# A change to a kernel

A Trainium2 kernel in raw Bass. Each change is traced through the code before it is run; then its result is given, and at the end why.

## The inputs

From the reference program:

~~~python
D_MODEL = 1024
BATCH = 1
SEQ = 256
DEPTH = 2
HEAD_DIM = 64
N_MIX_HEADS = D_MODEL // HEAD_DIM
A_Q_HEADS = N_MIX_HEADS // 2
A_KV_HEADS = 2
B_Q_HEADS = N_MIX_HEADS - A_Q_HEADS
B_KV_HEADS = 2
MIX_WIDTH = (A_Q_HEADS + B_Q_HEADS) * HEAD_DIM
QA_W = A_Q_HEADS * HEAD_DIM
KVA_W = A_KV_HEADS * HEAD_DIM
QB_W = B_Q_HEADS * HEAD_DIM
KVB_W = B_KV_HEADS * HEAD_DIM
IN_WIDTH = QA_W + 2 * KVA_W + QB_W + 2 * KVB_W
SPLITS = [QA_W, QA_W + KVA_W, QA_W + 2 * KVA_W, QA_W + 2 * KVA_W + QB_W,
          QA_W + 2 * KVA_W + QB_W + KVB_W]
BLOCK = 128
WINDOW = 128
GRID_W = 64
ROPE_THETA = 10000.0
ROPE_FREQS = HEAD_DIM // 4
PEER_HEADS = 8
PEER_NKEYS = 128
PEER_EXPERTS = PEER_NKEYS * PEER_NKEYS
PEER_DKEY = 256
PEER_TOPK = 16
PEER_CHUNK = 128
DEEPNORM_ALPHA = (2.0 * DEPTH) ** 0.25
DEEPNORM_BETA = (8.0 * DEPTH) ** -0.25
LN_EPS = 1e-5
RMS_EPS = 1e-6
NEG_INF = -1e30
DEPTH_2 = 1
CTX_LEN = 256
H_RET = 4
RET_DK = 128
RET_DV = 128
RET_W = H_RET * RET_DV
H_GDN = 4
def setup_inputs(seed=0):
    out = dict(first_inputs(seed))
    for name, value in second_inputs(seed + 1).items():
        if name != "x":
            out[name + "_2"] = value
    return out
def setup_inputs(seed=0):
    import zlib
    import numpy as np
    out = dict(_drawn_inputs(seed))
    spreads = {}
    factors = {'qn_g': 5.567,
     'kn_g': 4.302,
     'sink': 8.0,
     'gn_a_g': 3.649,
     'gn_b_g': 3.804,
     'norm_mix_post_2': 4.389,
     'norm_ffn_post_2': 6.248,
     'ret_gn_w_2': 5.081,
     'gdn_norm_w_2': 3.755}
    for name, (base, spread) in spreads.items():
        noise = np.random.default_rng([zlib.crc32(name.encode()), seed]).standard_normal(out[name].shape)
        drawn = base * np.exp(spread * noise) if base else spread * noise
        out[name] = jnp.asarray(drawn.astype(out[name].dtype))
    for name, factor in factors.items():
        out[name] = (out[name] * factor).astype(out[name].dtype)
    return out
~~~

## The kernel

This version passes the check below. Parts that the changes do not touch are left out, as marked.

~~~python
import concourse.bass as bass
from concourse import mybir
from contextlib import ExitStack
from itertools import chain
P = 128
ALU = mybir.AluOpType
ACT = mybir.ActivationFunctionType
F32 = mybir.dt.float32
U32 = mybir.dt.uint32
AX = mybir.AxisListType.X
T, D, NC_ = 256, 1024, 2
LAYERS = 2
# ... lines 13 to 32 left out
class Engine:
    def __init__(self, e, sem, at):
        self.e, self.sem, self.at, self.n, self.seen = e, sem, at, 0, {}
    def wait_ge(self, sem, value):
        if value and self.seen.get(sem.num, 0) < value:
            self.seen[sem.num] = value
            self.e.wait_ge(sem, value)
    def done(self, ins, *names):
        ins.then_inc(self.sem, 1)
        self.n += 1
        self.tell(*names)
# ... lines 44 to 61 left out
        self.done(self.e.scalar_tensor_tensor(out=o, in0=a, scalar=s, in1=b, op0=op0, op1=op1), *names)
# ... lines 63 to 76 left out
        self.done(self.e.max(out=o, in_=a), *names)
# ... lines 78 to 83 left out
        self.done(self.e.match_replace(out=o, in_to_replace=m, in_values=a, imm_value=x), *names)
# ... lines 85 to 126 left out
def run(*gens):
    for _ in together(*gens):
        pass
def advance(phases, n):
    for _ in range(n):
        next(phases, None)
GATHERS = 8
SUMS, OTHERS, MORE = ((0, 1), (2, 3)), (4, 5, 6, 7), (2, 3, 4, 5, 6, 7)
# ... lines 135 to 150 left out
def idle(n):
    for _ in range(n):
        yield
MOD_ASIDE = (4, 6, 8, 10)
BESIDE_WQ = ((2, 4, 3), (5, 6))
def padded(n, *gens):
    for _ in chain(*gens):
        n -= 1
        yield
    assert n >= 0
    yield from idle(n)
class Side:
    def __init__(self, x, ar, o, scratch, weights, rows, convs, convs2=(), convs3=()):
        def v(name, n, form, **k):
            return ar(o[name], 1024 * n).rearrange(form, **k)
        self.x, self.tag, self.T, self.weights = x, "x" if x else "ctx", scratch, weights
        self.row_blocks, self.conv_blocks, self.conv_blocks2, self.conv_blocks3 = rows, convs, convs2, convs3
        self.Rk, self.Rv = (v(n, 1, "p (c n) -> p c n", c=2) for n in ("Rk", "Rv"))
        n = 3 if x else 2
        self.GG = v("GG", n, "p (a c n) -> p a c n", a=n, c=2)
        self.GkT = v("GkT", 1, "p (k t) -> p k t", k=4)
        if x:
            self.Rq, self.Oret, self.Ogdn = (v(n, 1, "p (c n) -> p c n", c=2) for n in ("Rq", "Oret", "Ogdn"))
            self.RkT, self.RqT, self.GqT = (v(n, 1, "p (k t) -> p k t", k=4) for n in ("RkT", "RqT", "GqT"))
    def conv_scratch(self, lane):
# ... lines 176 to 189 stand in the diff
LAST_CHUNK = 6
PLACES = 13
PIECES = [[(t, part, i) for s in range(len(steps) + 1) for t, part in ((s, 0), (s, 1), (s - 1, 2))
           if 0 <= t < len(steps) for i in range(len(steps[t]))] for steps in WAVES]
PIECE_OF = [{x: n for n, x in enumerate(pieces)} for pieces in PIECES]
class MoeSide:
    def __init__(self, ar, modT, iu):
        two = lambda o, n: ar(o, n).rearrange("p (c n) -> p c n", c=2)
        self.Wt, self.sg, self.bi, self.Mk = (two(128 * i, 128) for i in range(4))
        self.g8, self.m8, self.kp = ar(512, 64), ar(576, 8), ar(584, 8)
        self.gsum, self.ssum, self.big = ar(592, 8), ar(600, 8), ar(608, 64)
        self.TW = ar(672, 256).rearrange("p (c e x) -> p c e x", c=2, x=2)
        self.RW, self.RWT, self.rkp = two(928, 256), two(1184, 256), two(1440, 128)
        self.Pm, self.key, self.order, self.rank, self.rev = (ar(1568 + 64 * i, 64) for i in range(5))
        self.ST = ar(1888, 128).rearrange("p (s x) -> p s x", x=2)
        self.ig, self.colm = ar(2016, 64), ar(2168, 1)
        self.OH = ar(2304, 2048).rearrange("p (c e s) -> p c e s", c=2, e=8)
        self.ysh = two(4352, 2048)
        self.xg = [ar(6400 + 1024 * i, 1024) for i in range(4)]
        self.XT, self.yb = ([ar(o + 1024 * i, 1024) for i in range(2)] for o in (10496, 12544))
        self.sgm, self.hid, self.hidT = ([ar(o + 256 * i, 256) for i in range(2)] for o in (14592, 15104, 15616))
        self.hsh = ar(15104, 512)
        self.spread = [ar(16128, 256), ar(0, 256)]
        self.sh2 = modT[:, 24:32]
        self.row_of = iu[:, 0:64]
        self.digits, self.expert = iu[:, 192:256], iu[:, 256:320]
def build(nc, d, out):
    import numpy as np
    ctx = ExitStack()
    with ctx:
# ... lines 220 to 224 left out
        s_pe, s_dve, s_act, s_pool, s_sp = (sem(f"{x}_done") for x in ("pe", "dve", "act", "pool", "sp"))
# ... lines 226 to 229 left out
        piece_sems = [[sem(f"piece{w}_{i}_loaded") for i in range(PLACES)] for w in range(2)]
        s_post = sem("post_loaded")
        xg_sems = [[sem(f"rows{w}_{i}_landed") for i in range(4)] for w in range(2)]
# ... lines 233 to 271 left out
        lanes = [[[sm(8) for _ in range(3)] for _ in range(2)] for _ in range(2)]
# ... lines 273 to 276 left out
        gsm = [[sm(4) for _ in range(3)] for _ in range(2)]
# ... lines 278 to 285 left out
        at = Counts()
# ... lines 287 to 349 left out
        def tensor_program(pe):
# ... lines 351 to 384 left out
            def heads_mm(b, pairs, *names):
                for hd in range(4):
                    sl = slice(hd * P, (hd + 1) * P)
                    ps = pairs(sl, hd)
                    for n, (l, r) in enumerate(ps):
# ... lines 390 to 506 left out
            def first_chunk(l):
# ... lines 508 to 515 left out
                if l == 0:
                    pe.wait_ge(*at("first consts"))
# ... lines 518 to 573 left out
            def second_chunk(l):
# ... lines 575 to 589 left out
                rows = out_rows(l, 1, MORE)
                next(rows)
                values(l, 0, 1, MORE)
                yield
                next(rows)
# ... lines 595 to 599 left out
                next(rows)
                yield
                next(rows)
# ... lines 603 to 605 left out
                for hf in range(2):
                    for i in (2 * hf, 2 * hf + 1):
# ... lines 608 to 611 left out
                        for _ in q:
# ... lines 613 to 630 left out
            def peer(l, background):
# ... lines 632 to 642 left out
                for n in range(256):
# ... lines 644 to 646 left out
                    advance(background, beside(l, n))
                for _ in background:
# ... lines 649 to 683 left out
            def conv_features(s, xT, kinds, lane, among, *ready, turns=None):
                cvv = s.conv_scratch(lane)[1].rearrange("p (m t) -> p m t", m=4)
                for a, name, area, f0 in kinds:
# ... lines 687 to 699 left out
                    for _ in range(3):
# ... lines 701 to 795 left out
            def context_rows():
                s = ctx_side
                xn = s.T(0, 4).rearrange("p (c n) -> p c n", c=2)
                for _ in range(3):
# ... lines 800 to 928 left out
            def moe():
# ... lines 930 to 947 left out
                for c in range(2):
                    b = fresh("rank", c)
                    if c == 1:
                        pe.mm(b[:, 0:64], C("ones"), m.Mk[:, 0, :], True, False)
                    pe.done(pe.mm(b[:, 0:64], C("up"), m.Mk[:, c, :], c == 0, True), ("ps", "rank", c))
# ... lines 953 to 958 left out
                def shared_down():
# ... lines 960 to 962 left out
                    for c in range(2):
                        for o in range(2):
                            b = fresh("sums", c, o, among=(1 + 2 * c + o,))
                            for f in range(2):
                                t = pe.mm(b[:, :], hv[:, f, c * P:(c + 1) * P],
                                          R(16, 2)[:, f * 1024 + o * 512:f * 1024 + o * 512 + 512], f == 0, False)
                    pe.done(t, ("used", "w_sh"))
                by_rank = [fresh("by rank", x) for x in range(2)]
                pe.wait_ge(*at("permutation"))
                for c in range(2):
                    pe.wait_ge(*at("out", "RWT", c))
                    for x in range(2):
                        part = slice(64 * x, 64 * x + 64)
                        t = pe.mm(by_rank[x][:, 64 * c:64 * c + 64], m.RWT[part, c, :], m.Pm[part, :])
                pe.done(t, ("ps", "by rank", 0), ("ps", "by rank", 1))
                shared_up(3)
                turning = (5, 6, 7)
                columns = fresh("columns", among=(0,))
                def one_hots(wave, chunk, places, columns, ranks, b):
                    pe.wait_ge(*at("onehot", wave, chunk))
                    for e, col, rs in zip(places, columns, ranks):
                        n = P // len(rs)
                        for x, r in enumerate(rs):
                            for c in range(2):
                                t = pe.mm(b[n * x:n * x + n, 2 * col:2 * col + 2], m.OH[:, c, e, n * x:n * x + n],
# ... lines 988 to 1000 stand in the diff
                def slots_again():
                    for k, rs in enumerate(AGAIN):
                        one_hots(1, k, [k % 8], [k], [rs], columns[:, SLOTS_AT[1][0]:])
                    pe.tell(("ps", "slots", 1, 0))
                def experts(wave, more):
                    steps = WAVES[wave]
                    def turn(s):
                        for k0 in (0, 4):
                            b = fresh("xT", wave, s, k0, among=turning)
                            pe.wait_ge(*at("rows", wave, s))
                            turn4(b, lambda k: m.xg[s % 4][:, k * P:(k + 1) * P], k0, "xT", wave, s, k0)
                    def up(s):
                        n, x = P // len(steps[s]), m.XT[s % 2]
                        b = fresh("up", wave, s, among=turning)
                        for k0 in (0, 4):
                            pe.wait_ge(*at("out", "xT", wave, s, k0))
                        for part in range(2):
                            for i in range(len(steps[s])):
                                pe.wait_ge(*at("loaded", "piece", wave, s, part, i))
                            for k in range(4 * part, 4 * part + 4):
                                for i in range(len(steps[s])):
                                    t = pe.mm(b[n * i:n * i + n, :], x[:, k * P + n * i:k * P + n * i + n],
                                              piece(wave, s, part, i)[:, (k % 4) * 512:(k % 4) * 512 + 512], k == 0, k == 7)
                            pe.done(t, ("used", "piece", wave, s, part))
                        pe.tell(("ps", "up", wave, s))
                    def turn_hidden(s):
                        pe.wait_ge(*at("hidden", wave, s))
                        if s >= 1:
                            pe.wait_ge(*at("out", "hT", wave, s - 1))
                        for f in range(2):
                            t = pe.tr(columns[:, f * P:(f + 1) * P], m.hid[s % 2][:, f * P:(f + 1) * P], ident)
                        pe.done(t, ("ps", "hT", wave, s))
                    def down(s):
                        n, x = P // len(steps[s]), m.hidT[s % 2]
                        for i in range(len(steps[s])):
                            pe.wait_ge(*at("loaded", "piece", wave, s, 2, i))
                        pe.wait_ge(*at("out", "hT", wave, s))
                        for o in range(2):
                            b = fresh("down", wave, s, o, among=turning)
                            for f in range(2):
                                for i in range(len(steps[s])):
                                    w = piece(wave, s, 2, i)
                                    t = pe.mm(b[n * i:n * i + n, :], x[:, f * P + n * i:f * P + n * i + n],
                                              w[:, f * 1024 + o * 512:f * 1024 + o * 512 + 512], f == 0, f == 1)
                            pe.done(t, ("ps", "down", wave, s, o))
                        pe.tell(("used", "piece", wave, s, 2))
                    def add(s):
# ... lines 1048 to 1056 stand in the diff
                        if s < len(steps):
                            up(s)
                        next(more, None)
                        if s + 1 < len(steps):
                            turn(s + 1)
                        if s >= 1:
                            down(s - 1)
                        if s < len(steps):
                            turn_hidden(s)
# ... lines 1066 to 1072 stand in the diff
                experts(0, more)
                pe.tell(("first wave",))
                pe.wait_ge(*at("first wave"))
                first, seen = pe.n, dict(pe.seen)
                with pe.e.If(over > 0):
                    slots_again()
                    experts(1, iter(()))
                with pe.e.Else():
                    pe.e.sem_inc(pe.sem, pe.n - first)
                pe.seen = seen
                pe.tell(("ps", "sums", 0), ("ps", "sums", 1))
            for l in range(LAYERS):
                first_chunk(l)
                if l:
                    peer(l, chain(second_chunk(l), context_states()))
                else:
                    peer(l, chain(second_chunk(l), padded(
                        len(CONTEXT_AT), context_rows(),
                        conv_features(ctx_side, hcT, ctx_side.conv_blocks, 0, OTHERS)), next_rows(1)))
            second()
        def vector_program(v):
            def take(o, *name):
                v.wait_ge(*at("ps", *name))
                v.cp(o, tile_of(*name)[:, :], ("out", *name))
# ... lines 1097 to 1120 left out
            def layer_norm(s, chunks, g, b, names):
                for _ in layer_norm_parts(s, chunks, g, b, names):
                    pass
            def layer_norm_parts(s, chunks, g, b, names):
                sums, q, r = st["sum"], st["ss"], st["rs"]
                for c in chunks:
                    if s == 0:
                        v.wait_ge(*at("loaded", "x", c))
                    v.red(sums[:, c:c + 1], h[:, c, :])
                yield
                for c in chunks:
                    v.ts(sums[:, c:c + 1], sums[:, c:c + 1], -1.0 / D, None, ALU.mult, None)
                    v.ts(h[:, c, :], h[:, c, :], sums[:, c:c + 1], None, ALU.add, None, ("cent", s, c))
# ... lines 1134 to 1147 left out
            def biases(c):
                S = powers_at(1, c)
                dist, mask = C("dist")[:, c * 256:(c + 1) * 256], C("mask")[:, c * 256:(c + 1) * 256]
                for u, hd in enumerate(HEADS):
# ... lines 1152 to 1266 left out
            def second_chunk(l):
# ... lines 1268 to 1304 left out
                for _ in norm:
# ... lines 1306 to 1308 left out
            def next_rows(l):
# ... lines 1310 to 1318 left out
                for _ in k:
# ... lines 1320 to 1324 left out
                for _ in q:
# ... lines 1326 to 1341 left out
            def peer(l, background):
# ... lines 1343 to 1348 left out
                def route(q, first=0, number=4):
                    c, hf = UNITS[q]
                    sc = SC[:, 1024 * hf:1024 * hf + 1024]
                    part = slice(256 * first, 256 * (first + number))
                    for j in (2 * hf + first // 2, 2 * hf + (first + number - 1) // 2):
                        v.wait_ge(*at("out", "s", l, c, j))
                    sc, other = sc[:, part], SC2[:, part]
                    k1, k2 = (slice(w * first, w * (first + number)) for w in (32, 16))
# ... lines 1357 to 1368 left out
                    to = slice(64 * q + 16 * first, 64 * q + 16 * (first + number))
                    t3 = heads(tv[:, k2], number)
                    v.tt(heads(gs[:, to], number), t3, t3[:, :, 0:1].to_broadcast([P, number, 16]), ALU.subtract,
                         ("g", l, q, first))
# ... lines 1373 to 1384 left out
                    v.cp(idx_u[:, to], x1[:, k2], ("idx", l, q, first))
                    yield
                def weights(q, first=0, number=4):
                    g = gs[:, 64 * q + 16 * first:64 * q + 16 * (first + number)]
                    v.wait_ge(*at("exp g", l, q, first))
                    s = s8[:, first:first + number]
                    v.red(s, heads(g, number))
                    v.recip(s, s)
                    v.tt(heads(g, number), heads(g, number), bc(s, 2, 16), ALU.mult, ("weights", l, q, first))
# ... lines 1394 to 1410 left out
                for _ in route(0, 0, 2):
                    pass
                second_half = route(0, 2, 2)
                first = finish(0)
                for n in range(256):
# ... lines 1416 to 1420 left out
                    if n == HALF_PIECES:
                        for _ in second_half:
# ... lines 1423 to 1433 left out
                    if n in NORM_AT:
                        next(first)
                    advance(background, beside(l, n))
                for _ in background:
                    pass
                for _ in finish(1):
# ... lines 1440 to 1497 left out
            def conv_features(s, kinds, lane):
# ... lines 1499 to 1503 left out
                for a, name, area, f0 in kinds:
                    for _ in range(3):
# ... lines 1506 to 1628 left out
                v.tt(S, S, tile_of(*g, "S")[:, :], ALU.add, ("out", *g, "S"))
# ... lines 1630 to 1656 left out
                v.tt(S, S, tile_of(*g, "S")[:, :], ALU.add, ("out", *g, "S"))
# ... lines 1658 to 1836 left out
            def gate_rows(tag, gate, gb, scr, w):
# ... lines 1838 to 1844 left out
                v.tt(gb, gb, w, ALU.mult, (tag, "gated"))
            def ffn_gate():
                v.wait_ge(*at("used", "onehot", 0, LAST_CHUNK))
                yield from gate_rows("ffn", modT[:, 40:48], hT_sb[:, D:2 * D], ar(2304, 512), hT_sb[:, 0:D])
            def moe():
# ... lines 1850 to 1866 left out
                v.cp(m.rank, m.digits)
                v.ts(m.rank, m.rank, -1.0, 63.0, ALU.mult, ALU.add)
                v.cp(m.expert, m.rank, ("order",))
                shares(1)
                for c in range(2):
                    v.wait_ge(*at("ps", "rank", c))
                    v.stt(m.RW[:, c, 0:64], m.Mk[:, c, :], -1000.0, tile_of("rank", c)[:, 0:64], ALU.mult, ALU.add,
                          ("out", "rank", c))
                    v.ts(m.RW[:, c, 0:64], m.RW[:, c, 0:64], 1000.0, None, ALU.add, None, ("RW", c))
                v.ts(m.Pm, m.rank, m.colm, None, ALU.is_equal, None, ("permutation",))
                for i, (rank, n) in enumerate(CAPACITIES):
                    v.ts(m.ssum[:, i:i + 1], m.order[:, rank:rank + 1], 64.0 * (n + 1), None, ALU.is_ge, None)
                for i in (1, 2):
                    v.tt(m.ssum[:, 0:1], m.ssum[:, 0:1], m.ssum[:, i:i + 1], ALU.max)
                v.cp(flag[:, 0:1], m.ssum[:, 0:1], ("over",))
                v.wait_ge(*at("ps", "by rank", 0))
                bt = [tile_of("by rank", x)[:, 0:128].rearrange("p (c e) -> p c e", c=2) for x in range(2)]
                v.cp(m.rkp, bt[0], ("out", "by rank", 0))
                v.cp(m.TW[:, :, :, 1], bt[1], ("out", "by rank", 1))
                def one_hots(chunk, first, by):
                    if chunk > 1:
                        v.wait_ge(*at("used", "onehot", 0, chunk - 2))
                    size = P // by
                    for c in range(2):
                        o = m.OH[:, c, 4 * (chunk % 2):4 * (chunk % 2) + 4, :].rearrange("p e (x s) -> p (e x) s", x=by)
                        v.tt(o, bc(C("iota")[:, 0:size], 1, 4 * by), bc(m.rkp[:, c, first:first + 4 * by], 2, size),
                             ALU.is_equal, ("onehot", 0, chunk))
                def rows(wave, g, o, n):
                    part, at0 = slice(o, o + n), SLOTS_AT[wave][g]
                    v.wait_ge(*at("ps", "slots", wave, g))
                    v.cp(m.ST[:, part], tile_of("columns")[:, at0:at0 + 2 * n].rearrange("p (e x) -> p e x", x=2))
                    x, ig = m.ST[:, part, 0], m.ig[:, part]
                    v.ts(ig, x, 0.0, 1000.0, ALU.is_equal, ALU.mult)
# ... lines 1900 to 1914 stand in the diff
                        v.wait_ge(*(at("used", "onehot", 1, k - 8) if k > 7 else at("used", "onehot", 0, LAST_CHUNK)))
                        by = len(rs)
                        for c in range(2):
                            o = m.OH[:, c, k % 8, :].rearrange("p (x s) -> p x s", x=by)
                            v.tt(o, bc(C("iota")[:, first:first + P // by], 1, by),
                                 bc(m.rkp[:, c, rs[0]:rs[0] + by], 2, P // by), ALU.is_equal, ("onehot", 1, k))
                    rows(1, 0, 0, 41)
                def experts(wave, more):
                    steps = WAVES[wave]
                    def turn(s):
                        v.wait_ge(*at("ps", "xT", wave, s, 0))
                        if s >= 2:
                            v.wait_ge(*at("ps", "up", wave, s - 2))
                        for j in range(4):
                            v.ts(m.XT[s % 2][:, j * P:(j + 1) * P], tile_of("xT", wave, s, 0)[:, j * P:(j + 1) * P],
                                 gs2[:, j:j + 1], m.sh2[:, j:j + 1], ALU.mult, ALU.add, ("out", "xT", wave, s, 0), chain=False)
                    def up(s):
                        g, hd = m.sgm[s % 2], m.hid[s % 2]
                        ps = tile_of("up", wave, s)
                        v.wait_ge(*at("up sigmoid", wave, s))
                        v.tt(g, g, ps[:, 0:256], ALU.mult)
                        if s >= 2:
                            v.wait_ge(*at("ps", "hT", wave, s - 2))
                        v.tt(hd, g, ps[:, 256:512], ALU.mult, ("out", "up", wave, s), ("hidden", wave, s))
                    def turn_hidden(s):
                        v.wait_ge(*at("ps", "hT", wave, s))
                        if s >= 2:
                            v.wait_ge(*at("ps", "down", wave, s - 2, 1))
                        v.cp(m.hidT[s % 2], tile_of("hT", wave, s)[:, 0:256], ("out", "hT", wave, s))
                    def down(s):
                        v.wait_ge(*at("ps", "down", wave, s, 0))
                        if s >= 2:
                            v.wait_ge(*at("added", wave, s - 2))
                        v.cp(m.yb[s % 2][:, 0:512], tile_of("down", wave, s, 0)[:, :], ("out", "down", wave, s, 0))
                    def spread(s):
                        if s >= 2:
                            v.wait_ge(*at("added", wave, s - 2))
                        v.ts(m.spread[s % 2], C("iota")[:, 0:256], m.ig[:, s:s + 1], m.ST[:, s, 1:2],
                             ALU.is_equal, ALU.mult, ("spread", wave, s))
                    turn(0)
                    for s in range(len(steps) + 1):
                        if s < len(steps):
                            up(s)
                        next(more, None)
                        if s + 1 < len(steps):
                            turn(s + 1)
                        if s >= 1:
                            down(s - 1)
                        if s < len(steps):
# ... lines 1964 to 1979 stand in the diff
                    v.e.sem_inc(v.sem, v.n - first)
                v.seen = seen
                for c in range(2):
                    v.wait_ge(*at("ffn", "sq", c))
                    v.tt(st["ss"][:, 2 * c:2 * c + 1], st["ss"][:, 2 * c:2 * c + 1], st["ss"][:, 2 * c + 1:2 * c + 2], ALU.add)
                    v.ts(st["rs"][:, c:c + 1], st["ss"][:, 2 * c:2 * c + 1], 1.0 / D, 1e-6, ALU.mult, ALU.add,
                         ("ffn", "var", c))
                for c in range(2):
                    v.wait_ge(*at("ffn", "rstd", c))
                    for o in range(2):
                        half = slice(512 * o, 512 * o + 512)
                        v.stt(m.ysh[:, c, half], tile_of("sums", c, o)[:, :], st["rs"][:, c:c + 1], ffn_gated[:, half],
                              ALU.mult, ALU.mult, ("out", "sums", c, o))
                    v.tt(h[:, c, :], h[:, c, :], m.ysh[:, c, :], ALU.add, ("ffn", "h", c))
            run(*(norm_of(0, c) for c in range(2)))
            v.tell(("used", "ln0", 0))
            v.wait_ge(*at("consts"))
            for l in range(LAYERS):
                first_chunk(l)
                if l:
                    peer(l, chain(second_chunk(l), context_states()))
                else:
                    peer(l, chain(second_chunk(l), padded(
# ... lines 2003 to 2005 left out
        def scalar_program(a):
# ... lines 2007 to 2173 left out
            def peer(l, background):
                def exp_of(q, first=0, number=4):
                    g = gs[:, 64 * q + 16 * first:64 * q + 16 * (first + number)]
                    a.wait_ge(*at("g", l, q, first))
                    a.act(g, g, ACT.Exp, ("exp g", l, q, first))
# ... lines 2179 to 2188 left out
                for n in range(256):
# ... lines 2190 to 2196 left out
                    advance(background, beside(l, n))
                for _ in background:
# ... lines 2199 to 2207 left out
            def row_features(s):
                for name, i, _ in s.row_blocks:
# ... lines 2210 to 2229 left out
            def conv_features(s, kinds, lane):
                raw, cv, _ = s.conv_scratch(lane)
                rw = raw.rearrange("p (m t) -> p m t", m=4)
                last = None
                for kind, name, area, f0 in kinds:
                    for _ in range(3):
# ... lines 2236 to 2242 left out
                    for _ in range(2):
# ... lines 2244 to 2314 left out
            def ret_chunk(s, dr, c, qe, *before):
                g = (s.tag, "ret", dr, c)
                if s.x:
# ... lines 2318 to 2322 left out
                    for _ in range(3 if dr == 0 else 1):
# ... lines 2324 to 2431 left out
            def moe():
# ... lines 2433 to 2440 left out
                def experts(wave):
                    steps = WAVES[wave]
# ... lines 2443 to 2445 left out
                            a.wait_ge(*at("ps", "up", wave, s - 2))
                        for j in range(4):
                            k = 4 + j
                            a.act(m.XT[s % 2][:, k * P:(k + 1) * P], tile_of("xT", wave, s, 4)[:, j * P:(j + 1) * P],
                                  ACT.Identity, ("out", "xT", wave, s, 4), chain=False,
                                  bias=m.sh2[:, k:k + 1], scale=gs2[:, k:k + 1])
                    def up(s):
                        if s >= 2:
                            a.wait_ge(*at("hidden", wave, s - 2))
                        a.wait_ge(*at("ps", "up", wave, s))
                        a.act(m.sgm[s % 2], tile_of("up", wave, s)[:, 0:256], ACT.Sigmoid, ("up sigmoid", wave, s))
                    def down(s):
                        a.wait_ge(*at("ps", "down", wave, s, 1))
                        if s >= 2:
                            a.wait_ge(*at("added", wave, s - 2))
                        a.cp(m.yb[s % 2][:, 512:1024], tile_of("down", wave, s, 1)[:, :], ("out", "down", wave, s, 1))
                    turn(0)
                    for s in range(len(steps) + 1):
                        if s < len(steps):
                            up(s)
                        if s + 1 < len(steps):
                            turn(s + 1)
                        if s >= 1:
                            down(s - 1)
# ... lines 2470 to 2485 stand in the diff
            for c in range(2):
                squares(0, c, ar(0, 1024))
            for l in range(LAYERS):
                first_chunk(l)
                if l:
                    peer(l, chain(second_chunk(l), context_states()))
                else:
                    peer(l, chain(second_chunk(l), padded(
                        len(CONTEXT_AT), context_rows(),
                        conv_features(ctx_side, ctx_side.conv_blocks, 0)), next_rows(1)))
            second()
        def gpsimd_program(g):
            mhalf = C("mhalf")
            def rsqrt(x, after, *name):
                g.wait_ge(*at(*after))
                g.tt(x, x, mhalf[:, 0:x.shape[-1]], ALU.pow, name)
            def rsqrt_by_chunk(x, tag):
                for c in range(2):
                    rsqrt(x[:, c:c + 1], (tag, "var", c), tag, "rstd", c)
            def rope(l, part, c):
                n = 2 if part == "k" else 8
                x, r, tmp = (KV[:, c, 384:512], rot_k[c], rope_k) if part == "k" else (raw_q[:, c, 0:512], rot_q, rope_q)
                rsqrt(asm[f"rs{c}"][:, 8:10] if part == "k" else asm[f"rs{c}"][:, 0:8], ("rope var", l, part, c),
# ... lines 2509 to 2545 left out
            def peer(l, background):
# ... lines 2547 to 2563 left out
                for n in range(256 + 5):
# ... lines 2565 to 2568 left out
                    if n >= 5:
                        advance(background, beside(l, n - 5))
                for _ in background:
# ... lines 2572 to 2589 left out
            def conv_features(s, kinds, lane):
                for a, name, area, f0 in kinds:
                    for _ in range(6):
# ... lines 2593 to 2599 left out
            def gdn_chunk(s, dr, c, TT):
# ... lines 2601 to 2607 left out
                for _ in range(3):
# ... lines 2609 to 2616 left out
                for _ in range(3):
                    yield
            def context_rows():
# ... lines 2620 to 2623 left out
                for _ in range(3):
# ... lines 2625 to 2639 left out
                    chain(idle(5), conv_features(s, s.conv_blocks3, 2)))
                lane_b = R(0, 7)
                def gdn_lane(dr, TT):
                    for c in ((0, 1) if dr == 0 else (1, 0)):
                        yield from gdn_chunk(s, dr, c, TT)
                def out_factors(kind):
                    for c in range(2):
                        rsqrt(asm[f"mr{c}"][:, 4 * kind:4 * kind + 4], ("y var", kind, c), "y rstd", kind, c)
                def ret_rows():
                    yield from idle(17)
                    out_factors(0)
                run(gdn_lane(0, [s.T(i) for i in range(13)]),
                    gdn_lane(1, [lane_b[:, 512 * i:512 * (i + 1)] for i in range(13)]), ret_rows())
                out_factors(1)
                for c in range(2):
                    for tag in ("mix", "h2"):
                        rsqrt(st["rs"][:, c:c + 1], (tag, "var", c), tag, "rstd", c)
                moe()
            def moe():
                m = moe_side
                g.wait_ge(*at("h2", 1))
                g.done(g.e.memset(ar(6400, 4096), 0.0))
                def experts(wave):
                    steps = WAVES[wave]
# ... lines 2664 to 2670 stand in the diff
                                               bounds_check=T - 1, oob_is_err=False).then_inc(xg_sems[wave][s % 4], 16)
                        at.put(("rows", wave, s), xg_sems[wave][s % 4], 16 * (s // 4 + 1))
                    g.wait_ge(g.sem, g.n)
                    for s in range(len(steps)):
                        fetch(s)
# ... lines 2676 to 2684 stand in the diff
            g.wait_ge(*at("first consts"))
            for c in range(2):
                rsqrt(st["rs"][:, c:c + 1], ("var", 0, c), "rstd", 0, c)
            g.wait_ge(*at("consts"))
            for l in range(LAYERS):
                first_chunk(l)
                if l:
                    peer(l, chain(second_chunk(l), context_states()))
                else:
                    peer(l, chain(second_chunk(l), padded(
                        len(CONTEXT_AT), context_rows(),
                        conv_features(ctx_side, ctx_side.conv_blocks, 0)), next_rows(1)))
            second()
        def sync_program(sp):
            def load(o, src, sem, *names, after=()):
                for name in after:
                    sp.wait_ge(*at(*name))
                sp.e.dma_start(o, src).then_inc(sem, 16)
                counts[sem.num] = counts.get(sem.num, 0) + 16
                for name in names:
                    at.put(name, sem, counts[sem.num])
            def block(i, k, src, *names, after=(), sems=ring_sems):
                load(R(i, k)[:, 0:src.shape[-1]], src, sems[i], *names, after=after)
            def row(i, r, *names, after=()):
                block(i, 1, d["rows"][r:r + 1, :].to_broadcast([P, D]), *names, after=after)
# ... lines 2710 to 2722 left out
            def norm_rows(r, name, l, after):
                for x, tile in enumerate((norm_g, norm_b)):
                    load(tile, d["rows"][r + x:r + x + 1, :].to_broadcast([P, D]), s_rows[x], ("loaded", name, l, x), after=after)
            counts = {}
            for c in range(2):
                load(h[:, c, :], d["x"][c * P:(c + 1) * P, :], s_x0[c], ("loaded", "x", c))
                if c == 0:
                    load(cst[:, 0:144], d["consts"][:, 0:144], s_cst[0], ("first consts",))
# ... lines 2731 to 2739 left out
            for l in range(LAYERS):
# ... lines 2741 to 2765 left out
                else:
                    load(ctx_rows, rows_of(d["ctx"]), s_ctx, ("loaded", "ctx"), after=[("used", "wq", 0, 3, 1)])
                    for i, (name, before) in enumerate((("Rk", ("used", "keys", 0)), ("Rv", ("used", "ctx", "Rk")),
# ... lines 2769 to 2786 left out
            for n, j in enumerate(GATE_ORDER):
# ... lines 2788 to 2792 left out
            block(19, 1, d["w_router"], ("loaded", "router"))
            block(0, 4, d["w_o2"][1], ("loaded", "w_o2", 1), after=[("used", "merge", 0, 1)])
            block(12, 4, d["w_gu_sh"], ("loaded", "w_sh gate"), after=[("used", "merge", 1, 1)])
            block(16, 2, d["w_down_sh"], ("loaded", "w_sh"))
            block(18, 1, d["router_bias"].to_broadcast([P, 64]), ("loaded", "router bias"), after=[("mix", "gated")])
            m = moe_side
            for c in range(2):
                sp.wait_ge(*at("h2", c))
            load(rows_of(x_tab), ar(16384, 2048).rearrange("p (c n) -> p c n", c=2), s_x, ("x stored",))
            def weights(wave, before):
                sp.wait_ge(*at("order"))
                e = {}
                for n, (s, part, i) in enumerate(PIECES[wave]):
                    rank = WAVES[wave][s][i]
                    if wave == 0 and n == 20:
                        load(hT_sb[:, 0:D], d["rows"][12:13, :].to_broadcast([P, D]), s_post, ("loaded", "ffn", "post"),
                             after=[("ps", "shared", 1)])
                    if part == 0:
                        e[rank] = sp.e.value_load(m.expert[0:1, rank:rank + 1], min_val=0, max_val=63) if at.known else 0
                    src = d["w_down"][bass.ds(e.pop(rank), 1), :, :] if part == 2 else \
                        d["w_gu"][bass.ds(e[rank], 1), :, 2048 * part:2048 * part + 2048]
                    old = [("used", "piece", wave, *PIECES[wave][n - PLACES][0:2])] if n >= PLACES else before(n)
                    load(piece(wave, s, part, i), src.rearrange("a p n -> (a p) n"), piece_sems[wave][n % PLACES],
                         ("loaded", "piece", wave, s, part, i), after=old)
# ... lines 2817 to 2826 stand in the diff
                load(out[c * P:(c + 1) * P, :], h[:, c, :], s_out, ("stored",), after=[("ffn", "h", c)])
            sp.wait_ge(*at("stored"))
        stand_in = StandIn()
        tensor_program(Tensor(stand_in, s_pe, at, banks, where))
        vector_program(Vector(stand_in, s_dve, at))
        scalar_program(Scalar(stand_in, s_act, at))
        gpsimd_program(Gpsimd(stand_in, s_pool, at))
        sync_program(Engine(stand_in, s_sp, at))
        at.known = True
        block = ctx.enter_context(nc.Block())
        @block.sync
        def _(e):
            sync_program(Engine(e, s_sp, at))
        @block.gpsimd
        def _(e):
            gpsimd_program(Gpsimd(e, s_pool, at))
        @block.scalar
        def _(e):
            scalar_program(Scalar(e, s_act, at))
        @block.vector
        def _(e):
            vector_program(Vector(e, s_dve, at))
        @block.tensor
        def _(e):
# ... lines 2851 to 2889 left out
    at, o = {}, 0
    for k, v in t.items():
        at[k] = (o, v.shape[1])
        o += v.shape[1]
    return at, o, np.ascontiguousarray(np.concatenate([v.astype(f) for v in t.values()], 1))
# ... lines 2895 to 2904 left out
def arrays_of(i):
# ... lines 2906 to 2908 left out
    rows = [a["ln_in_g"], a["ln_in_b"]]
    for l in range(LAYERS):
        rows += [a["ln1_g"][l], a["ln1_b"][l], a["ln2_g"][l], a["ln2_b"][l]]
    rows += [np.concatenate([a["ret_gn_w_2"][0], a["gdn_norm_w_2"][0]]), a["norm_mix_post_2"][0],
             a["norm_ffn_post_2"][0]]
    r["rows"] = np.stack(rows)
# ... lines 2915 to 2968 left out
~~~

## The check

Each version is built for the chip and then run in the instruction-level simulator with its race detector on. The run must end, and the outputs must be finite and agree with the reference within bounds. A version can fail by a data race, a semaphore race, a deadlock, NaN or inf, wrong values, a read of memory that it has not written, or a refusal by the build. The simulator fills memory that was never written with NaN and refuses most reads of bytes that still belong to an earlier tile.

## Change 1, to the kernel above

~~~diff
--- before.py
+++ after.py
@@ -176,14 +176,14 @@
         if lane == 2:
             return self.Oret.rearrange("p c n -> p (c n)"), self.Ogdn.rearrange("p c n -> p (c n)"), self.T(5)
         return self.T(8 * lane, 2), self.T(8 * lane + 2, 2), self.T(8 * lane + 4)
+GROUPS = ((0, ((2, 24),)), (4, ((1, 0), (2, 8), (4, 32))), (16, ((1, 4), (2, 16), (4, 48))))
 def expert_steps():
-    r = []
-    for i in range(8):
-        r += [(8 + 2 * i, 9 + 2 * i), tuple(range(32 + 4 * i, 36 + 4 * i)), (i,)]
-    return r + [(24 + 2 * i, 25 + 2 * i) for i in range(4)]
+    return [tuple(range(rank + by * i, rank + by * i + by)) for _, kinds in GROUPS for i in range(4) for by, rank in kinds]
+def group_of(s):
+    return max(g for g, (first, _) in enumerate(GROUPS) if s >= first)
 STEPS = expert_steps()
 CAPACITIES = ((0, 128), (8, 64), (32, 32))
-SLOTS_AT = ((256, 280, 304), (312,))
+SLOTS_AT = ((256, 264, 288), (312,))
 AGAIN = [(r,) for r in range(32)] + [(8, 9)] + [tuple(range(32 + 4 * i, 36 + 4 * i)) for i in range(8)]
 AGAIN_FROM = [128] * 8 + [64] * 24 + [192] + [32] * 8
 WAVES = (STEPS, AGAIN)
@@ -988,13 +988,14 @@
                                           m.TW[:, c, r, :], c == 0, c == 1)
                     pe.done(t, ("used", "onehot", wave, chunk))
                 def slots():
-                    for g in range(3):
-                        by = 3 if g < 2 else 1
+                    chunk = 0
+                    for g, (first, kinds) in enumerate(GROUPS):
+                        by = len(kinds)
                         for k in range(by):
-                            chunk = 3 * g + k
                             places = range(4 * (chunk % 2), 4 * (chunk % 2) + 4)
-                            one_hots(0, chunk, places, range(k, 4 * by, by), STEPS[12 * g + k:12 * g + 4 * by:by],
+                            one_hots(0, chunk, places, range(k, 4 * by, by), STEPS[first + k:first + 4 * by:by],
                                      columns[:, SLOTS_AT[0][g]:])
+                            chunk += 1
                             yield
                         pe.tell(("ps", "slots", 0, g))
                         yield
@@ -1048,9 +1049,12 @@
                         pe.wait_ge(*at("spread", wave, s))
                         for o in range(2):
                             pe.wait_ge(*at("out", "down", wave, s, o))
-                            for c in range(2):
+                        for c in range(2):
+                            for o in range(2):
                                 t = pe.mm(tile_of("sums", c, o)[:, :], m.spread[s % 2][:, c * P:(c + 1) * P],
                                           m.yb[s % 2][:, o * 512:o * 512 + 512], False, s == len(steps) - 1)
+                            if c == 0 and s == len(steps) - 1:
+                                pe.done(t, ("first sums", wave))
                         pe.done(t, ("added", wave, s))
                     turn(0)
                     for s in range(len(steps) + 1):
@@ -1066,7 +1070,7 @@
                         if s >= 1:
                             add(s - 1)
                 more = chain(slots(), idle(7), gate_rows("ffn", ar(2304, 1024), turning))
-                advance(more, 4)
+                advance(more, 3)
                 shared_down()
                 pe.wait_ge(*at("over"))
                 over = pe.e.value_load(flag[0:1, 0:1], min_val=0, max_val=1)
@@ -1900,15 +1904,13 @@
                     v.stt(ig, x, -1.0, ig, ALU.add, ALU.add)
                     v.cp(m.row_of[:, part], ig, ("slots", wave, g))
                 def slots():
-                    for g in range(3):
-                        one_hots(3 * g, 8 + 8 * g, 2)
-                        yield
-                        if g < 2:
-                            one_hots(3 * g + 1, 32 + 16 * g, 4)
+                    chunk = 0
+                    for g, (first, kinds) in enumerate(GROUPS):
+                        for by, rank in kinds:
+                            one_hots(chunk, rank, by)
+                            chunk += 1
                             yield
-                            one_hots(3 * g + 2, 4 * g, 1)
-                            yield
-                        rows(0, g, 12 * g, 12 if g < 2 else 4)
+                        rows(0, g, first, 4 * len(kinds))
                         yield
                 def slots_again():
                     for k, (rs, first) in enumerate(zip(AGAIN, AGAIN_FROM)):
@@ -1964,16 +1966,17 @@
                             turn_hidden(s)
                             spread(s)
                 more = chain(slots(), idle(6), ffn_gate())
-                advance(more, 4)
+                advance(more, 3)
                 v.wait_ge(*at("out", "shared", 1))
                 v.tt(m.hsh, m.ysh[:, 0, 0:512], m.ysh[:, 0, 512:1024], ALU.mult)
                 v.tt(m.hsh, m.hsh, m.ysh[:, 1, 0:512], ALU.mult, ("hidden", "shared"))
                 v.wait_ge(*at("over"))
                 over = v.e.value_load(flag[0:1, 0:1], min_val=0, max_val=1)
                 experts(0, more)
-                v.wait_ge(*at("first wave"))
+                v.wait_ge(v.sem, v.n)
                 first, seen = v.n, dict(v.seen)
                 with v.e.If(over > 0):
+                    v.wait_ge(*at("first wave"))
                     slots_again()
                     experts(1, iter(()))
                 with v.e.Else():
@@ -2470,16 +2473,21 @@
                 a.wait_ge(*at("over"))
                 over = a.e.value_load(flag[0:1, 0:1], min_val=0, max_val=1)
                 experts(0)
-                a.wait_ge(*at("first wave"))
+                a.wait_ge(*at("ffn", "gated"))
+                a.wait_ge(a.sem, a.n)
                 first, seen = a.n, dict(a.seen)
                 with a.e.If(over > 0):
+                    a.wait_ge(*at("first wave"))
                     experts(1)
+                    for c in range(2):
+                        a.wait_ge(*at("ps", "sums", c))
                 with a.e.Else():
                     a.e.sem_inc(a.sem, a.n - first)
+                    a.wait_ge(*at("first sums", 0))
                 a.seen = seen
-                a.wait_ge(*at("ffn", "gated"))
                 for c in range(2):
-                    a.wait_ge(*at("ps", "sums", c))
+                    if c:
+                        a.wait_ge(*at("first wave"))
                     for o in range(2):
                         a.act(ar(12544 + 1024 * c + 512 * o, 512), tile_of("sums", c, o)[:, :], ACT.Square,
                               ("ffn", "sq", c), accum_out=st["ss"][:, 2 * c + o:2 * c + o + 1])
@@ -2664,7 +2672,7 @@
                     index = lambda table, n: bass.IndirectOffsetOnAxis(ap=table[:, n:n + 1], axis=0)
                     def fetch(s):
                         g.wait_ge(*at("x stored"))
-                        g.wait_ge(*at("slots", wave, 0 if wave else s // 12))
+                        g.wait_ge(*at("slots", wave, 0 if wave else group_of(s)))
                         if s >= 4:
                             g.wait_ge(*at("ps", "xT", wave, s - 4, 4))
                         g.e.indirect_dma_start(out=m.xg[s % 4], out_offset=None, in_=x_tab, in_offset=index(m.row_of, s),
@@ -2676,9 +2684,9 @@
                 experts(0)
                 g.wait_ge(*at("over"))
                 over = g.e.value_load(flag[0:1, 0:1], min_val=0, max_val=1)
-                g.wait_ge(*at("first wave"))
                 seen = dict(g.seen)
                 with g.e.If(over > 0):
+                    g.wait_ge(*at("first wave"))
                     experts(1)
                 g.seen = seen
                 rsqrt_by_chunk(st["rs"], "ffn")
@@ -2817,10 +2825,10 @@
             weights(0, lambda n: [("used", "mo", 1)] if n < 6 else
                     [("ps", "shared", 1)] if n < 8 else [("used", "w_sh"), ("used", "router bias")] if n < 10 else [("x stored",)])
             sp.wait_ge(*at("over"))
-            sp.wait_ge(*at("first wave"))
             over = sp.e.value_load(flag[0:1, 0:1], min_val=0, max_val=1)
             seen = dict(sp.seen)
             with sp.e.If(over > 0):
+                sp.wait_ge(*at("first wave"))
                 weights(1, lambda n: [])
             sp.seen = seen
             for c in range(2):
~~~

### Trace

**1. The hunks in order.**
- GROUPS, expert_steps, group_of, SLOTS_AT: new step order; column ranges of the `columns` bank (bank 0).
- PE slots(): chunk numbering and STEPS slices follow GROUPS.
- PE add(): loops swapped to c outer, o inner; new name `("first sums", wave)` after c = 0 of the last step.
- PE advance 4 becomes 3.
- Vector slots(): the same regrouping, with rows(0, g, first, 4 * len(kinds)). Vector advance 4 becomes 3.
- Vector: "first wave" wait moves into the If; a wait on its own semaphore is added.
- Scalar: "first wave" wait moves into the If; "gated" and own-semaphore waits come before it; "ps sums" waits sit in the If, "first sums" in the Else; "first wave" before c = 1.
- GpSimd: fetch uses group_of; "first wave" moves into the If.
- Sync: "first wave" moves into the If.

**2. Step order and columns.** Group 0 gives steps 0–3: (24,25) … (30,31). Group 1 gives steps 4–15: (0,), (8,9), (32..35), …, (3,), (14,15), (44..47). Group 2 gives steps 16–27, from (4,), (16,17), (48..51). That makes 28 steps covering 64 ranks once. The columns are 256+8=264, 264+24=288, 288+24=312, so wave 1 at 312 with 41*2=82 ends at 394 of 512. No overlap with `hT` at 0..255.

**3. Do PE and Vector agree on chunks?** PE has chunk 0 in group 0, chunks 1–3 with `STEPS[4+k:16:3]`, and chunks 4–6 with `STEPS[16+k:28:3]`. Vector's `one_hots(chunk, rank, by)` compares ranks rank..rank+4*by-1; for chunk 2 that is 8..15, and PE's slice [5:16:3] is (8,9),(10,11),(12,13),(14,15). The last chunk is 6 = LAST_CHUNK. rows writes ST and ig at 0..3, 4..15 and 16..27. Consistent.

**4. Phases after advance 3.** Both sides make chunk 0, the slots of group 0, then chunk 1. Next, s=0 makes chunk 2, s=1 chunk 3, s=2 the group 1 rows, s=3..5 chunks 4..6, s=6 the group 2 rows. fetch(4) needs group 1; PE turn(4) comes in iteration 3, after Vector's iteration 2 is able to finish, and fetch(16) is far behind s=6. Vector's chunk 4 waits for use of chunk 2, done at PE's s=0. No cycle.

**5. Can PE write the `columns` bank while Vector's rows() reads it?** PE chunk 1 waits for `("onehot", 0, 1)`, which Vector increments after rows(0, 0) in its strict FIFO. At s=2 rows(0, 1) reads after up(2), and PE's turn_hidden(2) waits for hidden 2, which precedes that read. PE first does down(1), with its second bank drawn from the three `turning` banks. With a rotation the tiles up(2), xT(3,0), xT(3,4), down(1,0), down(1,1) put down(1,1) where xT(3,0) was, emptied by Vector's turn(3), after rows. The body of `fresh` is left out, so the rotation is not confirmed by a printed line; no fault is claimed here.

**6. Weight ring.** There are 192 pieces and 13 places. Piece n waits for the group of piece n-13, and a group has at most 4 pieces, so all of that group lies before n. The first places' `before(n)` depends on n only. No hang. At s with four experts after two, six values of `e` are alive, as in the old order 2, 4, 1.

**7. Gate rows.** They start one iteration later: PE at s=14, Vector at s=13, with 29 iterations in all. Their yield count is left out, so this stays undecided.

**8. The swapped add().** The banks are 1+2c+o. c = 0 writes banks 1 and 2, c = 1 banks 3 and 4. The groups were started in shared_down with f == 0, and all adds pass False, so loop order does not matter. "first sums" is counted after banks 1 and 2 are final. The last step is 27, reading yb[1] at 13568; Scalar's c = 0 squares write 12544..13567, yb[0], last read by add(26). The intended split is sound if Scalar really waits.

**9. Does Scalar really wait on the Else path?** The printed helper is:
`if value and self.seen.get(sem.num, 0) < value:` followed by `self.seen[sem.num] = value`.
A wait is emitted only when its value exceeds the recorded one. Scalar saves `first, seen = a.n, dict(a.seen)`. It then traces the If body: `a.wait_ge(*at("first wave"))`, `experts(1)`, and `a.wait_ge(*at("ps", "sums", c))`. All these raise `a.seen` for the PE semaphore up to PE's count at the end of wave 1. Restoration, `a.seen = seen`, comes only after the Else body.

Let PE's count at "first sums" be N. Then "added" 27 is N+1, "first wave" N+1, and "ps sums" N+1 plus every increment of the second wave, since PE's tell comes after the If. When the Else body is built, seen for the PE semaphore is that last value, above N. So `a.wait_ge(*at("first sums", 0))` tests false and emits nothing. At run time the Else branch did not execute the If's waits, so its instructions hold only the sem_inc.

**10. Does another wait cover c = 0?** The loop has `if c: a.wait_ge(*at("first wave"))`, none for c = 0. Before the branch are "ffn gated" and Scalar's own count. Scalar's last expert work is down(27), waiting for `("ps", "down", 0, 27, 1)` and copying to yb[1]. PE's add(27) waits for exactly this copy, `("out", "down", wave, s, o)` with o=1, before its first matmul. Thus the own-count wait releases Scalar at the moment PE is allowed to start add(27). "gated" is a Vector event built in `more`, inside Vector's expert loop, with nothing after add(27).

Scalar's Square then reads banks 1 and 2 over all partitions while PE accumulates into them. The Trainium skill's PSUM page says a TensorE write and a ScalarE read in one bank and quadrant collide, with no arbitration, and the reader mostly gets wrong data. The sum of squares would lack step 27's contribution too.

**11. Is that path taken?** `over` is set only when an expert exceeds its capacity of 128, 64 or 32 by rank; the second wave is the fallback. The If path is properly ordered by "ps sums". The Else path is the ordinary case, though the input's routing cannot be computed here.

**12. Remaining engines.** In Vector, PE, GpSimd and Sync, no wait stands in an Else. Vector's later reads of the sums wait for both "ffn sq" counts, the second behind "first wave", which is emitted because `a.seen = seen` restores the lower record. The sem_inc on Vector and Scalar follows a wait for their own full count, so no increment overtakes another.

**13. Weighing.** The unordered access of step 9 exists on every schedule of the no-overflow path. The rotation and the gate count are only open points. The forecast is a data race on PSUM banks 1 and 2 between PE's last add and Scalar's c = 0 squares.

Verdict before the run: it fails with a data race (chance of passing: 5 in 100).

### Result

The version failed with a data race.

~~~text
PsumBankConflict: PSUM bank conflict (core 0): Activation READ(ps1) and the earlier PE WRITE(ps1) both use PSUM bank 1, partitions 0-31, and nothing orders them: the earlier instruction is PE instruction #6440 and engine Activation is only synchronized with PE instructions through #6439.
Prior Instruction I-27259 :  PE Matmult wait:S[act_done]>=2317 out=[dt.float32@ps1_set:[[512, 128], [1, 512]]] in=[dt.float32@arena_set+13568:[[22528, 128], [1, 512]], dt.float32@arena_set:[[22528, 128], [1, 128]]] start_tensor_calc=False stop_tensor_calc=True tile_size=(128, 128) tile_position=(0, 0) 
Current Instruction I-12717 : ACT Activation wait:S[act_done]>=2563 out=[dt.float32@arena_set+12544:[[22528, 128], [1, 512]], dt.float32@small_set+644:[[1000, 128], [1, 1]]] in=[dt.float32@ps1_set:[[512, 128], [1, 512]], 0, 1, 0] func=ActivationFunctionType.Square  update:S[act_done]++1
~~~

## Trying a fix

Step 9 found it: with its wait never emitted, Activation's Square reads ps1 while synchronized with PE only through #6439; add(27)'s matmul is #6440. The record from before the branch is to be restored before the wait in the Else body is built; no other printed Else holds a wait.

~~~diff
--- before.py
+++ after.py
@@ -2484,4 +2484,5 @@
                 with a.e.Else():
                     a.e.sem_inc(a.sem, a.n - first)
+                    a.seen = dict(seen)
                     a.wait_ge(*at("first sums", 0))
                 a.seen = seen
~~~

The restored record is below the count of "first sums", so the Else emits the wait. PE reaches that count after its last writes to banks 1 and 2 and its reads of yb[0]; c = 1 still waits for "first wave". Later PE increments follow the counted one, so they do not race with the wait. A later fault in the tail could have been hidden, but the run already reached the Squares, which leaves little code untested. Chance of passing: 91 in 100.

The patched version passed the check.

The run confirms the diagnosis and the cure: with the record restored inside the Else, the wait for "first sums" is emitted, and the patched version passes (it was not run on a chip). It adds no more order than the change meant: c = 0 still does not wait for "first wave". The outer `a.seen = seen` then drops the new count again, which is harmless.

## Why change 1 failed

The rule is in the code: `wait_ge` emits a wait only above the recorded count, and the build records If and Else in turn although only one runs. Before the change, Scalar waited for "first wave" ahead of the branch and for "ps sums" after the restore. By the Trainium skill's PSUM page, a collision of a TensorE write and a ScalarE read is not arbitrated, so a chip could read wrong data too (not run).

The trace in hindsight. The forecast was right, and steps 9 and 10 decided it. Step 5's bank rotation and step 7's gate yield count rested on left-out lines; the patched version keeps both as they are and passes, so the check found no fault there. Step 11 left the path open. The message settles it: on the If path the `("ps", "sums", c)` waits would have covered the read, so the run took the Else path.

To carry over. When a wait stands in an Else branch and a helper skips waits it believes were already made, check that the helper's record there holds no wait that only the If body made.
